# A change to a kernel

A Trainium2 kernel in Tile for eight cores. Each change is traced through the code before it is run; then its result is given, and at the end why.

## The reference

~~~python
import jax, jax.numpy as jnp
from jax import lax
import numpy as np
D_MODEL = 1024
BATCH = 1
SEQ = 2048
DEPTH = 1
HEAD_DIM = 64
ATTN_WIDTH = 3 * D_MODEL // 4
N_ATTN_HEADS = ATTN_WIDTH // HEAD_DIM
CONV_WIDTH = D_MODEL - ATTN_WIDTH
MIX_WIDTH = ATTN_WIDTH + CONV_WIDTH
IN_WIDTH = 4 * ATTN_WIDTH + 4 * CONV_WIDTH
CONV_K = 3
DILATED_PATTERNS = ((128, 1), (512, 4), (2048, 16))
BLOCK = 128
ROPE_THETA = 10000.0
NORM_EPS = 1e-6
kernel_name = "hybrid_dilated_attn_shortconv_layer"
def rmsnorm(x, g):
    xf = x.astype(jnp.float32)
    y = xf * lax.rsqrt(jnp.mean(xf * xf, axis=-1, keepdims=True) + NORM_EPS)
    return (y * g.astype(jnp.float32)).astype(x.dtype)
def rope(t, pos):
    half = t.shape[-1] // 2
    inv_freq = ROPE_THETA ** (-jnp.arange(half, dtype=jnp.float32) * 2.0 / t.shape[-1])
    ang = pos.astype(jnp.float32)[:, None] * inv_freq[None, :]
    cos = jnp.cos(ang)[None, :, None, :]
    sin = jnp.sin(ang)[None, :, None, :]
    tf = t.astype(jnp.float32)
    t1, t2 = tf[..., :half], tf[..., half:]
    out = jnp.concatenate([t1 * cos - t2 * sin, t2 * cos + t1 * sin], axis=-1)
    return out.astype(t.dtype)
def banded_window_attn(q, k, v, window_keys):
    N, L, H, hd = q.shape
    Lp = -(-L // BLOCK) * BLOCK
    padw = ((0, 0), (0, Lp - L), (0, 0), (0, 0))
    q, k, v = jnp.pad(q, padw), jnp.pad(k, padw), jnp.pad(v, padw)
    nb = Lp // BLOCK
    qb = q.reshape(N, nb, BLOCK, H, hd)
    kb = k.reshape(N, nb, BLOCK, H, hd)
    vb = v.reshape(N, nb, BLOCK, H, hd)
    shift = ((0, 0), (1, 0), (0, 0), (0, 0), (0, 0))
    kk = jnp.concatenate([jnp.pad(kb, shift)[:, :-1], kb], axis=2)
    vv = jnp.concatenate([jnp.pad(vb, shift)[:, :-1], vb], axis=2)
    s = jnp.einsum('nbqhd,nbkhd->nbhqk', qb, kk).astype(jnp.float32) * (hd ** -0.5)
    qi = jnp.arange(BLOCK)[:, None]
    kj = jnp.arange(2 * BLOCK)[None, :]
    dist = qi + BLOCK - kj
    key_abs = jnp.arange(nb)[:, None, None] * BLOCK + kj[None] - BLOCK
    valid = (dist >= 0)[None] & (dist <= window_keys)[None] & (key_abs >= 0)
    s = jnp.where(valid[None, :, None], s, -jnp.inf)
    m = jnp.max(s, axis=-1, keepdims=True)
    p = jnp.exp(s - m)
    den = jnp.sum(p, axis=-1, keepdims=True)
    lse = (m + jnp.log(den))[..., 0]
    o = jnp.einsum('nbhqk,nbkhd->nbqhd', (p / den).astype(v.dtype), vv)
    o = o.reshape(N, Lp, H, hd)[:, :L]
    lse = lse.transpose(0, 1, 3, 2).reshape(N, Lp, H)[:, :L]
    return o, lse
def dilated_window_attn(q, k, v, window, dilation):
    B, S, H, hd = q.shape
    L = S // dilation
    def to_res(t):
        return t.reshape(B, L, dilation, H, hd).transpose(0, 2, 1, 3, 4).reshape(B * dilation, L, H, hd)
    o, lse = banded_window_attn(to_res(q), to_res(k), to_res(v), window // dilation)
    o = o.reshape(B, dilation, L, H, hd).transpose(0, 2, 1, 3, 4).reshape(B, S, H, hd)
    lse = lse.reshape(B, dilation, L, H).transpose(0, 2, 1, 3).reshape(B, S, H)
    return o, lse
def causal_depthwise_conv(u, w):
    S = u.shape[1]
    up = jnp.pad(u, ((0, 0), (CONV_K - 1, 0), (0, 0)))
    y = up[:, 0:S] * w[0]
    for j in range(1, CONV_K):
        y = y + up[:, j:j + S] * w[j]
    return y
def setup_float32(seed: int = 0) -> dict:
    key = jax.random.key(0)
    ks = jax.random.split(key, 6)
    x = jax.random.normal(ks[0], (BATCH, SEQ, D_MODEL), jnp.float32)
    norm_pre_g = 1.0 + 0.01 * jax.random.normal(ks[1], (D_MODEL,), jnp.float32)
    w_in = jax.random.normal(ks[2], (D_MODEL, IN_WIDTH), jnp.float32) * D_MODEL ** -0.5
    conv_w = jax.random.normal(ks[3], (CONV_K, CONV_WIDTH), jnp.float32) * CONV_K ** -0.5
    w_out = jax.random.normal(ks[4], (MIX_WIDTH, D_MODEL), jnp.float32) * MIX_WIDTH ** -0.5
    norm_post_g = 1.0 + 0.01 * jax.random.normal(ks[5], (D_MODEL,), jnp.float32)
    return {"x": x, "norm_pre_g": norm_pre_g, "w_in": w_in, "conv_w": conv_w,
            "w_out": w_out, "norm_post_g": norm_post_g}
def reference_float32(x, norm_pre_g, w_in, conv_w, w_out, norm_post_g):
    B, S, _ = x.shape
    pos = jnp.arange(S)
    for _layer in range(DEPTH):
        h = rmsnorm(x, norm_pre_g)
        z = jnp.einsum('bsd,de->bse', h, w_in)
        A, C = ATTN_WIDTH, CONV_WIDTH
        cuts = np.cumsum([A, A, A, A, C, C, C])
        q, k, v, g_attn, c_h, c_b, c_c, g_conv = jnp.split(z, cuts, axis=-1)
        q = rope(q.reshape(B, S, N_ATTN_HEADS, HEAD_DIM), pos)
        k = rope(k.reshape(B, S, N_ATTN_HEADS, HEAD_DIM), pos)
        v = v.reshape(B, S, N_ATTN_HEADS, HEAD_DIM)
        outs, lses = [], []
        for window, dilation in DILATED_PATTERNS:
            o_i, lse_i = dilated_window_attn(q, k, v, window, dilation)
            outs.append(o_i)
            lses.append(lse_i)
        mix_w = jax.nn.softmax(jnp.stack(lses, axis=0), axis=0)
        o = jnp.sum(mix_w[..., None] * jnp.stack(outs, axis=0).astype(jnp.float32), axis=0)
        attn_out = o.astype(x.dtype).reshape(B, S, ATTN_WIDTH) * jax.nn.silu(g_attn)
        conv_out = c_b * causal_depthwise_conv(c_c * c_h, conv_w.astype(x.dtype))
        conv_out = conv_out * jax.nn.silu(g_conv)
        mixed = jnp.concatenate([attn_out, conv_out], axis=-1)
        y = jnp.einsum('bse,ed->bsd', mixed, w_out)
        x = x + rmsnorm(y, norm_post_g)
    return x
_drawn_inputs = setup_float32
def setup_float32(seed=0):
    import zlib
    import numpy as np
    out = dict(_drawn_inputs(seed))
    spreads = {}
    factors = {'norm_pre_g': 3.561, 'norm_post_g': 7.66}
    for name, (base, spread) in spreads.items():
        noise = np.random.default_rng([zlib.crc32(name.encode()), seed]).standard_normal(out[name].shape)
        drawn = base * np.exp(spread * noise) if base else spread * noise
        out[name] = __import__('jax').numpy.asarray(drawn.astype(out[name].dtype))
    for name, factor in factors.items():
        out[name] = (out[name] * factor).astype(out[name].dtype)
    return out
def setup_inputs():
    return {k: jnp.asarray(v).astype(jnp.bfloat16) for k, v in setup_float32(0).items()}
def reference(**inputs):
    out = reference_float32(**{k: v.astype(jnp.float32) for k, v in inputs.items()})
    return jax.tree.map(lambda v: v.astype(jnp.bfloat16), out)
~~~

## The kernel

This version passes the check below.

~~~python
import numpy as np
import ml_dtypes
from concourse import mybir
import concourse.bass as bass
BF = mybir.dt.bfloat16
F32 = mybir.dt.float32
ACTF = mybir.ActivationFunctionType
ALU = mybir.AluOpType
SHIFT = 24.0
LO, HI = float(np.exp(-70.0)), float(np.exp(70.0))
NPBF = ml_dtypes.bfloat16
def input_shard_spec():
    return {}
def _consts():
    pos = np.arange(2048, dtype=np.float64)
    inv = 10000.0 ** (-np.arange(32, dtype=np.float64) * 2.0 / 64)
    ang = inv[:, None] * pos[None, :]
    cos = np.tile(np.cos(ang), (4, 1))
    s = np.sin(ang)
    sin = np.concatenate([-s, s, -s, s], 0)
    cs = np.stack([cos, sin], 1).astype(NPBF)
    perm = np.zeros((128, 128))
    for p in range(128):
        perm[p ^ 32, p] = 1.0
    ident = np.eye(128)
    sq = np.stack([ident, perm], 1).astype(NPBF)
    k = np.arange(128)[:, None]
    mb = np.zeros((2, 128, 192))
    for par in range(2):
        a, i = np.divmod(np.arange(64), 32)
        q = 64 * a + 32 * par + i
        R, c = np.divmod(np.arange(64), 8)
        j4 = 16 * R + 8 * par + c
        R, c = np.divmod(np.arange(16), 2)
        j16 = 4 * R + 2 * par + c
        mb[par, :, 0:64] = k <= q[None]
        mb[par, :, 64:128] = k <= j4[None]
        for t in range(4):
            mb[par, :, 128 + 16 * t:144 + 16 * t] = k <= 32 * t + j16[None]
    mbp = np.zeros((2, 128, 128))
    for par in range(2):
        a, i = np.divmod(np.arange(64), 32)
        q = 64 * a + 32 * par + i
        R, c = np.divmod(np.arange(64), 8)
        j4 = 16 * R + 8 * par + c
        mbp[par, :, 0:64] = k >= q[None]
        mbp[par, :, 64:128] = k >= j4[None]
    maskb = np.concatenate([mb, mbp], 2).astype(NPBF)
    sel = np.zeros((8, 14, 128))
    for i in range(6):
        sel[i, i, 0:64] = 1
        if i >= 4:
            sel[i + 2, i, 64:128] = 1
    for i in range(4):
        for p in range(2):
            sel[2 * i + p, 6 + 2 * i + p, 64:128] = 1
    pair = (np.arange(128)[:, None] % 64 == np.arange(128)[None] % 64).astype(np.float32)
    hm = np.ones((8, 8), np.float32)
    hm[0, 0:2] = 0.0
    return cs, sq, maskb, sel.astype(NPBF), pair, hm
def _exact_consts():
    ang = np.arange(2048, dtype=np.float64)[:, None] * (10000.0 ** (-np.arange(32, dtype=np.float64) * 2.0 / 64))[None]
    c, s = np.cos(ang), np.sin(ang)
    rp = np.concatenate([c, c, -s, s], 1).astype(np.float32)
    qi = np.arange(128)[:, None]
    kj = np.arange(256)[None]
    ok = (qi + 128 - kj >= 0) & (qi + 128 - kj <= 128)
    mk = np.stack([ok, ok & (kj >= 128)], 0)
    return rp, np.where(mk, 0.0, -1e30).astype(np.float32), np.eye(128).astype(NPBF)
def exact_path(tc, ins, out):
    nc = tc.nc
    x = ins["x"][0]
    rp_d, mk_d, id_d = [nc.inline_tensor(a, name=f"ecst{i}") for i, a in enumerate(_exact_consts())]
    qkv = nc.dram_tensor("e_qkv", [2048, 2304], BF)
    gz = nc.dram_tensor("e_gz", [2048, 1280], F32)
    uz = nc.dram_tensor("e_uz", [2050, 256], F32)
    num = nc.dram_tensor("e_num", [3, 2048, 768], F32)
    md = nc.dram_tensor("e_md", [3, 2048, 24], F32)
    with tc.sbuf_pool(name="ec", bufs=1) as ec:
        idn = ec.tile([128, 128], BF, name="e_idn")
        nc.sync.dma_start(out=idn[:], in_=id_d[:, :])
        g8 = ec.tile([128, 1024], BF, name="e_g")
        nc.sync.dma_start(out=g8[:], in_=ins["norm_pre_g"].rearrange("(o d) -> o d", o=1).broadcast_to([128, 1024]))
        gp = ec.tile([128, 1024], BF, name="e_gp")
        nc.sync.dma_start(out=gp[:], in_=ins["norm_post_g"].rearrange("(o d) -> o d", o=1).broadcast_to([128, 1024]))
        cw = ec.tile([128, 3, 256], BF, name="e_cw")
        for j in range(3):
            nc.sync.dma_start(out=cw[:, j, :], in_=ins["conv_w"][j:j + 1, :].broadcast_to([128, 256]))
        mh = ec.tile([128, 1], F32, name="e_mh")
        nc.vector.memset(mh[:], -0.5)
        zr = ec.tile([2, 256], F32, name="e_zr")
        nc.vector.memset(zr[:], 0.0)
        nc.sync.dma_start(out=uz[0:2, :], in_=zr[:])
        def rms(wkp, xt):
            sq = wkp.tile([128, 1024], F32, name="e_sq")
            ss = wkp.tile([128, 1], F32, name="e_ss")
            nc.scalar.activation(sq[:], xt, ACTF.Square, accum_out=ss[:])
            nc.vector.tensor_scalar(ss[:], ss[:], 1.0 / 1024, 1e-6, op0=ALU.mult, op1=ALU.add)
            nc.gpsimd.tensor_tensor(ss[:], ss[:], mh[:], op=ALU.pow)
            return ss
        def silu(wkp, z, n, name):
            th = wkp.tile([128, n], F32, name=name)
            nc.scalar.activation(th[:], z, ACTF.Tanh, scale=0.5)
            nc.vector.tensor_scalar(th[:], th[:], 0.5, 0.5, op0=ALU.mult, op1=ALU.add)
            nc.vector.tensor_tensor(th[:], th[:], z, op=ALU.mult)
            return th
        with tc.sbuf_pool(name="e1", bufs=1) as e1, tc.psum_pool(name="ep1", bufs=2) as ep:
            wi = e1.tile([128, 8, 4096], BF, name="e_wi")
            nc.sync.dma_start(out=wi[:], in_=ins["w_in"].rearrange("(k p) e -> p k e", p=128))
            with tc.For_i(0, 16, 1) as i:
                r0 = i * 128
                xt = e1.tile([128, 1024], BF, name="e_x")
                nc.sync.dma_start(out=xt[:], in_=x[bass.ds(r0, 128), :])
                rp = e1.tile([128, 4, 32], F32, name="e_rp")
                nc.sync.dma_start(out=rp[:], in_=rp_d[bass.ds(r0, 128), :].rearrange("p (a f) -> p a f", a=4))
                rs = rms(e1, xt[:])
                h = e1.tile([128, 1024], BF, name="e_h")
                nc.vector.scalar_tensor_tensor(h[:], xt[:], rs[:], g8[:], op0=ALU.mult, op1=ALU.mult)
                hT = e1.tile([128, 8, 128], BF, name="e_hT")
                for k in range(8):
                    tp = ep.tile([128, 128], BF, name="e_tp")
                    nc.tensor.transpose(tp[:], h[:, 128 * k:128 * k + 128], idn[:])
                    nc.vector.tensor_copy(hT[:, k, :], tp[:])
                z = e1.tile([128, 4096], F32, name="e_z")
                for e in range(8):
                    ps = ep.tile([128, 512], F32, name="e_ps")
                    for k in range(8):
                        nc.tensor.matmul(ps[:], hT[:, k, :], wi[:, k, 512 * e:512 * e + 512], start=(k == 0), stop=(k == 7))
                    nc.scalar.activation(z[:, 512 * e:512 * e + 512], ps[:], ACTF.Copy)
                ro = e1.tile([128, 2304], BF, name="e_ro")
                zv = z[:, 0:1536].rearrange("p (h a f) -> p h a f", a=2, f=32)
                t1 = e1.tile([128, 24, 2, 32], F32, name="e_t1")
                t2 = e1.tile([128, 24, 2, 32], F32, name="e_t2")
                nc.vector.tensor_tensor(t1[:], zv, rp[:, 0:2, :].unsqueeze(1).to_broadcast([128, 24, 2, 32]), op=ALU.mult)
                for a in range(2):
                    nc.vector.tensor_tensor(t2[:, :, a, :], zv[:, :, 1 - a, :], rp[:, 2 + a, :].unsqueeze(1).to_broadcast([128, 24, 32]), op=ALU.mult)
                nc.vector.tensor_tensor(ro[:, 0:1536], t1[:].rearrange("p h a f -> p (h a f)"), t2[:].rearrange("p h a f -> p (h a f)"), op=ALU.add)
                nc.scalar.activation(ro[:, 1536:2304], z[:, 1536:2304], ACTF.Copy)
                nc.sync.dma_start(out=qkv[bass.ds(r0, 128), :], in_=ro[:])
                go = e1.tile([128, 1280], F32, name="e_go")
                nc.vector.tensor_copy(go[:, 0:768], silu(e1, z[:, 2304:3072], 768, "e_s1")[:])
                nc.vector.tensor_tensor(go[:, 768:1024], silu(e1, z[:, 3840:4096], 256, "e_s2")[:], z[:, 3328:3584], op=ALU.mult)
                nc.vector.memset(go[:, 1024:1280], 0.0)
                nc.sync.dma_start(out=gz[bass.ds(r0, 128), :], in_=go[:])
                u = e1.tile([128, 256], F32, name="e_u")
                nc.vector.tensor_tensor(u[:], z[:, 3072:3328], z[:, 3584:3840], op=ALU.mult)
                nc.sync.dma_start(out=uz[bass.ds(r0 + 2, 128), :], in_=u[:])
        for pi, d in enumerate((1, 4, 16)):
            with tc.sbuf_pool(name=f"e2_{d}", bufs=1) as e2, tc.psum_pool(name=f"ep2_{d}", bufs=2) as ep:
                nb = 16 // d
                with tc.For_i(0, 16, 1) as u:
                    res = u // nb
                    blk = u % nb
                    fst = (nb - blk) // nb
                    def rows(t, s, c0, c1):
                        return t[bass.ds(s, 128, d), c0:c1]
                    mk = e2.tile([128, 256], F32, name="e_mk")
                    nc.sync.dma_start(out=mk[:], in_=mk_d[bass.ds(fst, 1), :, :].rearrange("o p f -> p (o f)"))
                    cur = nc.s_assert_within(blk * (128 * d) + res, 0, 2047 - 127 * d, skip_runtime_bounds_check_because="blk < 16 // d and res < d")
                    prv = nc.s_assert_within((blk - 1 + fst) * (128 * d) + res, 0, 2047 - 127 * d, skip_runtime_bounds_check_because="the first block is its own predecessor")
                    qc = e2.tile([128, 2304], BF, name="e_qc")
                    nc.sync.dma_start(out=qc[:], in_=rows(qkv, cur, 0, 2304))
                    kp = e2.tile([128, 1536], BF, name="e_kp")
                    nc.sync.dma_start(out=kp[:], in_=rows(qkv, prv, 768, 2304))
                    nm = e2.tile([128, 768], F32, name="e_nm")
                    mo = e2.tile([128, 24], F32, name="e_mo")
                    for h2 in range(6):
                        tp = ep.tile([128, 3, 128], BF, name="e_tq")
                        for j, src in enumerate((qc[:, 128 * h2:128 * h2 + 128], kp[:, 128 * h2:128 * h2 + 128], qc[:, 768 + 128 * h2:896 + 128 * h2])):
                            nc.tensor.transpose(tp[:, j, :], src, idn[:])
                        qk = e2.tile([128, 3, 128], BF, name="e_qk")
                        nc.vector.tensor_copy(qk[:], tp[:])
                        for hh in range(2):
                            hd = 2 * h2 + hh
                            pr = slice(64 * hh, 64 * hh + 64)
                            sp_ = ep.tile([128, 256], F32, name="e_sp")
                            nc.tensor.matmul(sp_[:], qk[pr, 0, :], qk[pr, 1:3, :].rearrange("p a k -> p (a k)"), start=True, stop=True)
                            s = e2.tile([128, 256], F32, name="e_s")
                            nc.vector.scalar_tensor_tensor(s[:], sp_[:], 0.125, mk[:], op0=ALU.mult, op1=ALU.add)
                            nc.vector.reduce_max(mo[:, hd:hd + 1], s[:], axis=mybir.AxisListType.X)
                            ng = e2.tile([128, 1], F32, name="e_ng")
                            nc.vector.tensor_scalar(ng[:], mo[:, hd:hd + 1], -1.0, None, op0=ALU.mult)
                            p = e2.tile([128, 256], BF, name="e_p")
                            nc.scalar.activation(p[:], s[:], ACTF.Exp, bias=ng[:], accum_out=mo[:, 12 + hd:13 + hd])
                            pt = ep.tile([128, 2, 128], BF, name="e_pt")
                            for j in range(2):
                                nc.tensor.transpose(pt[:, j, :], p[:, 128 * j:128 * j + 128], idn[:])
                            pT = e2.tile([128, 2, 128], BF, name="e_pT")
                            nc.vector.tensor_copy(pT[:], pt[:])
                            op_ = ep.tile([128, 64], F32, name="e_op")
                            nc.tensor.matmul(op_[:], pT[:, 0, :], kp[:, 768 + 64 * hd:832 + 64 * hd], start=True, stop=False)
                            nc.tensor.matmul(op_[:], pT[:, 1, :], qc[:, 1536 + 64 * hd:1600 + 64 * hd], start=False, stop=True)
                            nc.vector.tensor_copy(nm[:, 64 * hd:64 * hd + 64], op_[:])
                    nc.sync.dma_start(out=rows(num[pi], cur, 0, 768), in_=nm[:])
                    nc.sync.dma_start(out=rows(md[pi], cur, 0, 24), in_=mo[:])
        with tc.sbuf_pool(name="e3", bufs=1) as e3, tc.psum_pool(name="ep3", bufs=2) as ep:
            wo = e3.tile([128, 8, 1024], BF, name="e_wo")
            nc.sync.dma_start(out=wo[:], in_=ins["w_out"].rearrange("(k p) d -> p k d", p=128))
            with tc.For_i(0, 16, 1) as i:
                r0 = i * 128
                nm = e3.tile([128, 3, 768], F32, name="e_nm3")
                mo = e3.tile([128, 3, 24], F32, name="e_mo3")
                for pi in range(3):
                    nc.sync.dma_start(out=nm[:, pi, :], in_=num[pi, bass.ds(r0, 128), :])
                    nc.sync.dma_start(out=mo[:, pi, :], in_=md[pi, bass.ds(r0, 128), :])
                go = e3.tile([128, 1280], F32, name="e_go3")
                nc.sync.dma_start(out=go[:], in_=gz[bass.ds(r0, 128), :])
                us = e3.tile([128, 3, 256], F32, name="e_us")
                for j in range(3):
                    nc.sync.dma_start(out=us[:, j, :], in_=uz[bass.ds(r0 + j, 128), :])
                xt = e3.tile([128, 1024], BF, name="e_x3")
                nc.sync.dma_start(out=xt[:], in_=x[bass.ds(r0, 128), :])
                mx = e3.tile([128, 12], F32, name="e_mx")
                nc.vector.tensor_tensor(mx[:], mo[:, 0, 0:12], mo[:, 1, 0:12], op=ALU.max)
                nc.vector.tensor_tensor(mx[:], mx[:], mo[:, 2, 0:12], op=ALU.max)
                w = e3.tile([128, 3, 12], F32, name="e_w")
                D = e3.tile([128, 12], F32, name="e_D")
                t = e3.tile([128, 12], F32, name="e_t")
                for pi in range(3):
                    nc.vector.tensor_tensor(w[:, pi, :], mo[:, pi, 0:12], mx[:], op=ALU.subtract)
                    nc.scalar.activation(w[:, pi, :], w[:, pi, :], ACTF.Exp)
                    if pi == 0:
                        nc.vector.tensor_tensor(D[:], w[:, 0, :], mo[:, 0, 12:24], op=ALU.mult)
                    else:
                        nc.vector.tensor_tensor(t[:], w[:, pi, :], mo[:, pi, 12:24], op=ALU.mult)
                        nc.vector.tensor_tensor(D[:], D[:], t[:], op=ALU.add)
                nc.vector.reciprocal(D[:], D[:])
                o = e3.tile([128, 12, 64], F32, name="e_o")
                for pi in range(3):
                    nc.vector.tensor_tensor(w[:, pi, :], w[:, pi, :], D[:], op=ALU.mult)
                    nv = nm[:, pi, :].rearrange("p (h e) -> p h e", h=12)
                    nc.vector.tensor_tensor(nv, nv, w[:, pi, :].unsqueeze(2).to_broadcast([128, 12, 64]), op=ALU.mult)
                    if pi == 1:
                        nc.vector.tensor_tensor(o[:], nm[:, 0, :].rearrange("p (h e) -> p h e", h=12), nv, op=ALU.add)
                    if pi == 2:
                        nc.vector.tensor_tensor(o[:], o[:], nv, op=ALU.add)
                mix = e3.tile([128, 1024], BF, name="e_mix")
                nc.vector.tensor_tensor(mix[:, 0:768], o[:].rearrange("p h e -> p (h e)"), go[:, 0:768], op=ALU.mult)
                for j in range(3):
                    nc.vector.tensor_tensor(us[:, j, :], us[:, j, :], cw[:, j, :], op=ALU.mult)
                    if j:
                        nc.vector.tensor_tensor(us[:, 0, :], us[:, 0, :], us[:, j, :], op=ALU.add)
                nc.vector.tensor_tensor(mix[:, 768:1024], us[:, 0, :], go[:, 768:1024], op=ALU.mult)
                mT = e3.tile([128, 8, 128], BF, name="e_mT")
                for k in range(8):
                    tp = ep.tile([128, 128], BF, name="e_tp3")
                    nc.tensor.transpose(tp[:], mix[:, 128 * k:128 * k + 128], idn[:])
                    nc.vector.tensor_copy(mT[:, k, :], tp[:])
                y = e3.tile([128, 1024], F32, name="e_y")
                for hf in range(2):
                    ps = ep.tile([128, 512], F32, name="e_ps3")
                    for k in range(8):
                        nc.tensor.matmul(ps[:], mT[:, k, :], wo[:, k, 512 * hf:512 * hf + 512], start=(k == 0), stop=(k == 7))
                    nc.scalar.activation(y[:, 512 * hf:512 * hf + 512], ps[:], ACTF.Copy)
                rs = rms(e3, y[:])
                nc.vector.scalar_tensor_tensor(y[:], y[:], rs[:], gp[:], op0=ALU.mult, op1=ALU.mult)
                ot = e3.tile([128, 1024], BF, name="e_ot")
                nc.vector.tensor_tensor(ot[:], y[:], xt[:], op=ALU.add)
                nc.sync.dma_start(out=out[bass.ds(r0, 128), :], in_=ot[:])
def kernel(tc, ins, outs):
    nc = tc.nc
    out = outs[0][0]
    with tc.sbuf_pool(name="fl", bufs=1) as fl:
        bsum = fl.tile([1, 1], F32, name="bsum")
        bint = fl.tile([1, 1], mybir.dt.int32, name="bint")
        main_path(tc, ins, out, bsum, bint)
        bad = nc.values_load(bint[:], min_val=0, max_val=1)
        with tc.If(bad != 0):
            exact_path(tc, ins, out)
def main_path(tc, ins, out, bsum, bint):
    nc = tc.nc
    x = ins["x"][0]
    w_in, w_out, conv_w = ins["w_in"], ins["w_out"], ins["conv_w"]
    cs_d, sq_d, mb_d, sel_d, pair_d, hm_d = [
        nc.inline_tensor(a, name=f"cst{i}") for i, a in enumerate(_consts())
    ]
    pid = nc.sync.partition_id()
    pidg = nc.gpsimd.partition_id()
    pidv = nc.vector.partition_id()
    parv = (pidv % 2) * 32
    with (
        tc.sbuf_pool(name="sb", bufs=1) as sb,
        tc.sbuf_pool(name="wk", bufs=2) as wk,
        tc.sbuf_pool(name="pp", bufs=4) as pp,
        tc.sbuf_pool(name="w1", bufs=1) as w1,
        tc.psum_pool(name="pm", bufs=2) as pm,
        tc.psum_pool(name="pst", bufs=4) as pst,
        tc.psum_pool(name="po", bufs=1) as po,
    ):
        xo = sb.tile([128, 2, 1024], BF, name="xo")
        for t in range(4):
            nc.sync.dma_start(
                out=xo[64 * (t % 2):64 * (t % 2) + 64, t // 2, :],
                in_=x[bass.ds(pid * 64 + 512 * t, 64), :])
        sq = sb.tile([128, 2, 128], BF, name="sq")
        nc.scalar.dma_start(out=sq[:], in_=sq_d[:, :, :])
        ident = sq[:, 0, :]
        perm = sq[:, 1, :]
        g8 = sb.tile([14, 128], BF, name="g8")
        nc.scalar.dma_start(out=g8[0:8, :], in_=ins["norm_pre_g"].rearrange("(k p) -> k p", k=8))
        nc.scalar.dma_start(out=g8[8:14, :], in_=conv_w.rearrange("j (a p) -> (j a) p", p=128))
        wgc = sb.tile([128, 8, 1792], BF, name="wgc")
        wgc_src = w_in[:, 2304:4096].rearrange("(k p) e -> p k e", p=128)
        for a, b in ((0, 384), (384, 768)):
            nc.sync.dma_start(out=wgc[:, :, a:b], in_=wgc_src[:, :, a:b])
        wqkv = sb.tile([128, 3, 8, 128], BF, name="wqkv")
        offa = nc.s_assert_within(pid * 128 - ((pid + 2) // 8) * 192, 0, 704, skip_runtime_bounds_check_because="pid is in range(8)")
        offb = (pid // 2) * 128 + 64
        for m in (1, 0, 2):
            nc.sync.dma_start(out=wqkv[:, m, :, 0:64],
                              in_=w_in[:, bass.ds(offa + 768 * m, 64)].rearrange("(k p) e -> p k e", p=128))
            nc.sync.dma_start(out=wqkv[:, m, :, 64:128],
                              in_=w_in[:, bass.ds(offb + 768 * m, 64)].rearrange("(k p) e -> p k e", p=128))
        mh = sb.tile([128, 1], F32, name="mh")
        nc.vector.memset(mh[:], -0.5)
        nsh = sb.tile([128, 1], F32, name="nsh")
        nc.vector.memset(nsh[:], -SHIFT)
        one8 = sb.tile([8, 1], F32, name="one8")
        nc.vector.memset(one8[:], 1.0)
        V1 = sb.tile([128, 16, 192], BF, name="V1")
        V4 = sb.tile([128, 16, 192], BF, name="V4")
        V16 = sb.tile([128, 16, 192], BF, name="V16")
        nc.gpsimd.memset(V1[:, :, 64:128], 1.0)
        ss = sb.tile([128, 2], F32, name="ss")
        ho = sb.tile([128, 2, 1024], BF, name="ho")
        nc.scalar.activation(ho[:, 0, :], xo[:, 0, :], ACTF.Square, accum_out=ss[:, 0:1])
        nc.vector.scalar_tensor_tensor(ho[:, 1, :], xo[:, 1, :], 1.0, xo[:, 1, :], op0=ALU.mult, op1=ALU.mult, accum_out=ss[:, 1:2])
        rr = sb.tile([128, 2], F32, name="rr")
        for a in range(2):
            nc.vector.tensor_scalar(rr[:, a:a + 1], ss[:, a:a + 1], 1.0 / 1024, 1e-6, op0=ALU.mult, op1=ALU.add)
            nc.gpsimd.tensor_tensor(rr[:, a:a + 1], rr[:, a:a + 1], mh[:], op=ALU.pow)
            nc.vector.tensor_scalar(ho[:, a, :], xo[:, a, :], rr[:, a:a + 1], None, op0=ALU.mult)
        gps = pst.tile([128, 14], BF, name="s")
        nc.tensor.transpose(gps[:], g8[:], ident[0:14, 0:14])
        gT = sb.tile([128, 8], F32, name="gT")
        nc.vector.tensor_copy(gT[:], gps[:, 0:8])
        cwT = sb.tile([128, 6], F32, name="cwT")
        nc.vector.tensor_scalar(cwT[:], gps[:, 8:14], 0.5, None, op0=ALU.mult)
        hT = sb.tile([128, 8, 4, 66], BF, name="hT")
        for a in range(2):
            for k4 in range(2):
                tp = pst.tile([128, 4, 128], BF, name="s")
                for kk in range(4):
                    k = 4 * k4 + kk
                    nc.tensor.transpose(tp[:, kk, :], ho[:, a, 128 * k:128 * k + 128], ident)
                for kk in range(4):
                    k = 4 * k4 + kk
                    o_ = hT[:, k, 2 * a:2 * a + 2, 2:66]
                    i_ = tp[:, kk, :].rearrange("p (t i) -> p t i", t=2)
                    if kk % 2 == 0:
                        nc.vector.tensor_scalar(o_, i_, gT[:, k:k + 1], None, op0=ALU.mult)
                    else:
                        nc.scalar.activation(o_, i_, ACTF.Copy, scale=gT[:, k:k + 1])
        ev = [sb.tile([128, 8, 512], BF, name=f"ev{t}") for t in range(4)]
        rc = [sb.tile([128, 8, 64], BF, name=f"rc{t}") for t in range(4)]
        dn = [sb.tile([8, 96], BF, name=f"dn{t}") for t in range(4)]
        bad8 = sb.tile([1, 8, 4], BF, name="bad8")
        badc = sb.tile([8, 4], F32, name="badc")
        gat = [nc.dram_tensor(f"gatd{t}", [128, 8, 512], BF) if t < 2 else sb.tile([128, 8, 512], BF, name=f"gat{t}") for t in range(4)]
        with tc.collective(replica_groups=[list(range(8))],
                           shared_outs=[e[:] for e in ev + rc + dn + gat + [bad8]], sems=13) as cc:
            for t in range(4):
                n = cc.remote_dma_broadcast_einops(ev[t][:], hT[:, :, t, 2:66], remote_sem=cc.sems[t],
                                                   repeat="R p k f -> S p k (R f)")
                cc.wait_inc(cc.sems[t], n, acquire=[ev[t][:]])
            with tc.issue_after(cc.last_trigger.ins):
                xh = sb.tile([8, 1024], BF, name="xh")
                nc.gpsimd.dma_start(out=xh[0:2, :], in_=x[bass.ds((pidg * 64 + 2046) % 2048, 2), :])
                for t in range(1, 4):
                    nc.gpsimd.dma_start(out=xh[2 * t:2 * t + 2, :], in_=x[bass.ds(pidg * 64 + (512 * t - 2), 2), :])
                hm = sb.tile([8, 1], F32, name="hm")
                nc.gpsimd.dma_start(out=hm[:], in_=hm_d[bass.ds(pidg, 1), :].rearrange("o p -> p o"))
                cs = sb.tile([128, 2, 2048], BF, name="cs")
                nc.gpsimd.dma_start(out=cs[:], in_=cs_d[:, :, :])
                mb = sb.tile([128, 320], BF, name="mb")
                nc.gpsimd.dma_start(out=mb[:], in_=mb_d[bass.ds(pidg % 2, 1), :, :].rearrange("o p f -> p (o f)"))
                for a, b in ((768, 1280), (1280, 1792)):
                    nc.gpsimd.dma_start(out=wgc[:, :, a:b], in_=wgc_src[:, :, a:b])
                sel = sb.tile([8, 14, 128], BF, name="sel")
                nc.gpsimd.dma_start(out=sel[:], in_=sel_d[:, :, :])
                pair = sb.tile([128, 128], F32, name="pair")
                nc.gpsimd.dma_start(out=pair[:], in_=pair_d[:, :])
                wo = sb.tile([128, 8, 1024], BF, name="wo")
                nc.gpsimd.dma_start(out=wo[:], in_=w_out.rearrange("(k p) d -> p k d", p=128))
                gp = sb.tile([128, 512], BF, name="gp")
                xr = sb.tile([128, 4, 512], BF, name="xr")
                for h in range(2):
                    nc.gpsimd.dma_start(out=gp[64 * h:64 * h + 64, :],
                                        in_=ins["norm_post_g"][512 * h:512 * h + 512].rearrange("(o d) -> o d", o=1).broadcast_to([64, 512]))
                    nc.gpsimd.dma_start(out=xr[64 * h:64 * h + 64, :, :],
                                        in_=x.rearrange("(t n) d -> n t d", t=4)[bass.ds(pidg * 64, 64), :, 512 * h:512 * h + 512])
            ssh = sb.tile([8, 1], F32, name="ssh")
            hh = sb.tile([8, 1024], BF, name="hh")
            rh = sb.tile([8, 1], F32, name="rh")
            def halo():
                nc.scalar.activation(hh[:], xh[:], ACTF.Square, accum_out=ssh[:])
                nc.vector.tensor_scalar(rh[:], ssh[:], 1.0 / 1024, 1e-6, op0=ALU.mult, op1=ALU.add)
                nc.gpsimd.tensor_tensor(rh[:], rh[:], mh[0:8, :], op=ALU.pow)
                nc.vector.tensor_scalar(hh[:], xh[:], rh[:], hm[:], op0=ALU.mult, op1=ALU.mult)
                tph = pst.tile([128, 8, 8], BF, name="s")
                for k in range(8):
                    nc.tensor.transpose(tph[:, k, :], hh[:, 128 * k:128 * k + 128], ident[0:8, 0:8])
                nc.vector.tensor_tensor(hT[:, :, :, 0:2], tph[:].rearrange("p k (t i) -> p k t i", t=4),
                                        gT[:].unsqueeze(2).unsqueeze(3).to_broadcast([128, 8, 4, 2]), op=ALU.mult)
            sg = sb.tile([128, 6, 256], BF, name="sg")
            hTo = hT[:, :, :, 2:66]
            def silu2(dst, ps):
                th = w1.tile([128, 256], F32, name="th")
                nc.scalar.activation(th[:], ps, ACTF.Tanh, scale=0.5)
                nc.vector.scalar_tensor_tensor(dst, th[:], 1.0, ps, op0=ALU.add, op1=ALU.mult)
            def gate(i):
                ps = pm.tile([128, 512], F32, name="mm")
                for k in range(8):
                    nc.tensor.matmul(ps[:, 0:256], wgc[:, k, 128 * i:128 * i + 128], hTo[:, k], start=(k == 0), stop=(k == 7))
                silu2(sg[:, i, :], ps[:, 0:256])
            cv = sb.tile([128, 2, 256], BF, name="cv")
            def conv(a):
                def proj(c, halo):
                    ps = pm.tile([128, 512], F32, name="mm")
                    n = 264 if halo else 256
                    for k in range(8):
                        nc.tensor.matmul(ps[:, 0:n], wgc[:, k, 768 + 256 * c + 128 * a:768 + 256 * c + 128 * a + 128],
                                         hT[:, k] if halo else hTo[:, k], start=(k == 0), stop=(k == 7))
                    return ps[:, 0:n]
                ch = proj(0, True)
                chs = w1.tile([128, 264], F32, name="chs")
                nc.scalar.activation(chs[:], ch, ACTF.Copy)
                c_c = proj(2, True)
                u = w1.tile([128, 4, 66], F32, name="u")
                nc.vector.tensor_tensor(u[:].rearrange("p t i -> p (t i)"), chs[:], c_c, op=ALU.mult)
                y = w1.tile([128, 4, 64], F32, name="y")
                nc.vector.tensor_scalar(y[:], u[:, :, 0:64], cwT[:, a:a + 1], None, op0=ALU.mult)
                for j in (1, 2):
                    nc.vector.scalar_tensor_tensor(y[:], u[:, :, j:j + 64], cwT[:, 2 * j + a:2 * j + a + 1], y[:], op0=ALU.mult, op1=ALU.add)
                cb = proj(1, False)
                y2 = w1.tile([128, 256], F32, name="y2")
                nc.vector.tensor_tensor(y2[:], y[:].rearrange("p t i -> p (t i)"), cb, op=ALU.mult)
                gc = proj(3, False)
                sgc = w1.tile([128, 256], F32, name="sgc")
                silu2(sgc[:], gc)
                nc.vector.tensor_tensor(cv[:, a, :], y2[:], sgc[:], op=ALU.mult)
            K = sb.tile([128, 2048], BF, name="K")
            Qs = [sb.tile([128, 512], BF, name=f"Q{t}") for t in range(4)]
            def proj_pieces(t):
                def pr(m):
                    ps = pm.tile([128, 512], F32, name="mm")
                    for k in range(8):
                        nc.tensor.matmul(ps[:], wqkv[:, m, k, :], ev[t][:, k, :], start=(k == 0), stop=(k == 7))
                    z = wk.tile([128, 512], BF, name="z")
                    nc.scalar.activation(z[:], ps[:], ACTF.Copy)
                    t1 = wk.tile([128, 512], BF, name="t1")
                    nc.vector.tensor_tensor(t1[:], z[:], cs[:, 0, 512 * t:512 * t + 512], op=ALU.mult)
                    return z, t1
                def rot(z, t1):
                    pr_ = pm.tile([128, 512], F32, name="mm")
                    nc.tensor.matmul(pr_[:], perm, z[:], start=True, stop=True)
                    t2 = wk.tile([128, 512], BF, name="t2")
                    nc.vector.tensor_tensor(t2[:], pr_[:], cs[:, 1, 512 * t:512 * t + 512], op=ALU.mult)
                    return t1, t2
                zk = pr(1)
                yield
                pv = pm.tile([128, 512], F32, name="mm")
                def vv(j):
                    for k in range(8):
                        nc.tensor.matmul(pv[:, 128 * j:128 * j + 128], ev[t][:, k, 128 * j:128 * j + 128], wqkv[:, 2, k, :],
                                         start=(k == 0), stop=(k == 7))
                vv(0)
                vv(1)
                yield
                vv(2)
                vv(3)
                v1v = V1[:, 4 * t:4 * t + 4, :].rearrange("p b (c e) -> p b c e", c=3)[:, :, 0::2, :]
                nc.vector.tensor_copy(v1v, pv[:].rearrange("p (b c e) -> p b c e", b=4, c=2))
                for j in range(4):
                    src = V1[:, 4 * t + j, :]
                    d4 = V4[32 * j:32 * j + 32, 4 * t:4 * t + 4, :]
                    d16 = V16[32 * t + 8 * j:32 * t + 8 * j + 8, :, :]
                    nc.sync.dma_start(out=d4, in_=src)
                    nc.sync.dma_start(out=d16, in_=src)
                t1, t2 = rot(*zk)
                nc.vector.tensor_tensor(K[:, 512 * t:512 * t + 512], t1[:], t2[:], op=ALU.add)
                yield
                zq = pr(0)
                yield
                t1, t2 = rot(*zq)
                Q = Qs[t]
                nc.vector.tensor_tensor(Q[0:64, :], t1[0:64, :], t2[0:64, :], op=ALU.add)
                nc.vector.tensor_tensor(
                    Q[64:128, 0:256].rearrange("p (r i) -> p r i", r=8),
                    t1[64:128, :].rearrange("p (r i) -> p r i", r=8)[:, :, bass.ds(parv, 32)],
                    t2[64:128, :].rearrange("p (r i) -> p r i", r=8)[:, :, bass.ds(parv, 32)], op=ALU.add)
                yield
            def attn_pieces(t):
                Q = Qs[t]
                oA = po.tile([128, 512], F32, name="oA")
                oB = po.tile([128, 256], F32, name="oB")
                first = [True, True]
                QA, QB, KA, KB = Q[0:64, :], Q[64:128, :], K[0:64, :], K[64:128, :]
                def scores(blocks, nA, m, base, cm, moff):
                    n, nB = len(blocks), nA // 2
                    sA = pst.tile([128, 512], F32, name="s")
                    sB = pst.tile([128, 256], F32, name="s")
                    for i, (ks, vt, qa, qb) in enumerate(blocks):
                        nc.tensor.matmul(sA[0:m, nA * i:nA * i + nA], KA[:, ks], QA[:, qa], start=True, stop=True)
                        nc.tensor.matmul(sB[0:m, nB * i:nB * (i + 1)], KB[:, ks], QB[:, qb], start=True, stop=True)
                    pA = pp.tile([128, 512], BF, name="pA")
                    pB = pp.tile([128, 256], BF, name="pB")
                    nc.scalar.activation(pA[0:m, 0:nA * n], sA[0:m, 0:nA * n], ACTF.Exp, scale=0.125, bias=nsh[0:m, :])
                    a = pA[0:m, 0:n * nA].rearrange("p (b q) -> p b q", b=n)
                    nc.gpsimd.affine_select(a, a, pattern=[[0, n], [-cm, nA]], compare_op=ALU.is_ge, fill=0.0, base=base, channel_multiplier=cm)
                    nc.scalar.activation(pB[0:m, 0:nB * n], sB[0:m, 0:nB * n], ACTF.Exp, scale=0.125, bias=nsh[0:m, :])
                    b = pB[0:m, 0:n * nB].rearrange("p (b q) -> p b q", b=n)
                    nc.vector.tensor_tensor(b, b, mb[0:m, moff:moff + nB].unsqueeze(1).to_broadcast([m, n, nB]), op=ALU.mult)
                    return pA, pB
                def pvs(p, blocks, nA, m):
                    pA, pB = p
                    for i, (ks, vt, qa, qb) in enumerate(blocks):
                        nc.tensor.matmul(oA[:, qa], vt[0:m, 0:128], pA[0:m, nA * i:nA * i + nA], start=first[0], stop=False, skip_group_check=True)
                        first[0] = False
                    for i, (ks, vt, qa, qb) in enumerate(blocks):
                        nc.tensor.matmul(oB[:, qb], vt[0:m, 64:192], pB[0:m, nA // 2 * i:nA // 2 * (i + 1)], start=first[1], stop=False, skip_group_check=True)
                        first[1] = False
                S_ = slice
                c0 = 4 * t
                def d1(bs, d):
                    return [(S_(128 * (b - d), 128 * (b - d) + 128), V1[:, b - d, :], S_(128 * (b - c0), 128 * (b - c0) + 128), S_(64 * (b - c0), 64 * (b - c0) + 64)) for b in bs]
                def d4(tk):
                    return [(S_(512 * tk + r, 512 * tk + 512, 4), V4[:, 4 * tk + r, :], S_(r, 512, 4), S_(r, 256, 4)) for r in range(4)]
                jobs = [(d1(range(c0, c0 + 4), 0), 128, 128, 0, -1, 0),
                        (d1(range(max(c0, 1), c0 + 4), 1), 128, 128, 0, 1, 192)]
                if t:
                    jobs.append((d4(t - 1), 128, 128, 0, 1, 256))
                jobs.append((d4(t), 128, 128, 0, -1, 64))
                jobs.append(([(S_(r, 512 * (t + 1), 16), V16[:, r, :], S_(r, 512, 16), S_(r, 256, 16)) for r in range(16)], 32, 32 * (t + 1), 32 * t, -1, 128 + 16 * t))
                ps = {}
                for i in range(len(jobs) + 2):
                    if i < len(jobs):
                        ps[i] = scores(*jobs[i])
                    if i >= 2:
                        pvs(ps.pop(i - 2), *jobs[i - 2][:3])
                    if i >= 1:
                        yield
                tA = wk.tile([128, 512], BF, name="tA")
                tB = wk.tile([128, 256], BF, name="tB")
                nc.vector.tensor_copy(tA[:], oA[:])
                nc.scalar.activation(tB[:], oB[:], ACTF.Copy)
                s_ = cc.sems[4 + t]
                n = cc.remote_dma_broadcast_einops(rc[t][0:64], tA[0:64, :], remote_sem=s_, rearrange="R p (S f) -> S p R f")
                n += cc.remote_dma_broadcast_einops(dn[t][:, 0:64], tA[64:65, :], remote_sem=s_, rearrange="R p (S f) -> S (R p) f")
                n += cc.remote_dma_broadcast_einops(rc[t][64:128, 0:4, :].rearrange("p a (b f) -> p (a b) f", b=2), tB[64:128, :], remote_sem=s_, rearrange="R p (S f) -> S p R f")
                n += cc.remote_dma_broadcast_einops(dn[t][:, 64:96], tB[0:1, :], remote_sem=s_, rearrange="R p (S f) -> S (R p) f")
                cc.wait_inc(s_, n, acquire=[rc[t][:], dn[t][:]])
                yield
            def out_pieces(t):
                cl = wk.tile([8, 96], BF, name="cl")
                nc.vector.tensor_scalar(cl[:], dn[t][:], LO, HI, op0=ALU.max, op1=ALU.min)
                nc.vector.scalar_tensor_tensor(cl[:], cl[:], 1.0, dn[t][:], op0=ALU.mult, op1=ALU.not_equal, accum_out=badc[:, t:t + 1])
                if t == 3:
                    bp = pm.tile([1, 4], F32, name="mm")
                    nc.tensor.matmul(bp[:], one8[:], badc[:], start=True, stop=True)
                    bs = sb.tile([1, 4], BF, name="bs")
                    nc.vector.tensor_copy(bs[:], bp[:])
                    n = cc.remote_dma_broadcast_einops(bad8[:], bs[:], remote_sem=cc.sems[12], repeat="R p f -> S p R f")
                    cc.wait_inc(cc.sems[12], n, acquire=[bad8[:]])
                    nc.vector.tensor_reduce(bsum[:], bad8[:].rearrange("p r f -> p (r f)"), axis=mybir.AxisListType.X, op=ALU.add)
                    nc.vector.tensor_scalar(bint[:], bsum[:], 0.0, None, op0=ALU.is_gt)
                rd = wk.tile([8, 96], F32, name="rd")
                nc.vector.reciprocal(rd[:], dn[t][:])
                rdb = wk.tile([8, 96], BF, name="rdb")
                nc.vector.tensor_scalar(rdb[:], rd[:], 0.5, None, op0=ALU.mult)
                rb = pm.tile([128, 6, 64], F32, name="mm")
                for i in range(6):
                    nc.tensor.matmul(rb[:, i, :], sel[:, i, :], rdb[:, 0:64], start=True, stop=(i >= 4), skip_group_check=True)
                    if i < 4:
                        for p in range(2):
                            nc.tensor.matmul(rb[:, i, 32 * p:32 * p + 32], sel[:, 6 + 2 * i + p, :], rdb[:, 64:96], start=False, stop=(p == 1), skip_group_check=True)
                nc.vector.tensor_copy(rc[t][64:128, 4:6, :], rc[t][0:64, 6:8, :])
                m1 = wk.tile([128, 6, 64], BF, name="m1")
                nc.vector.tensor_tensor(m1[:], rc[t][:, 0:6, :], sg[:, :, 64 * t:64 * t + 64], op=ALU.mult)
                mx = wk.tile([128, 6, 64], BF, name="mx")
                nc.vector.tensor_tensor(mx[:], m1[:], rb[:], op=ALU.mult)
                yield
                yp = pm.tile([128, 512], F32, name="mm")
                for i in (6, 7, 0, 1, 2, 3, 4, 5):
                    lhs = mx[:, i, :] if i < 6 else cv[:, i - 6, 64 * t:64 * t + 64]
                    for h in range(2):
                        nc.tensor.matmul(yp[64 * h:64 * h + 64, :], lhs, wo[:, i, 512 * h:512 * h + 512], start=(i == 6), stop=(i == 5), skip_group_check=True)
                yc = wk.tile([128, 512], F32, name="yc")
                nc.vector.tensor_copy(yc[:], yp[:])
                jk = w1.tile([128, 512], BF, name="jk")
                sy = wk.tile([128, 1], F32, name="sy")
                nc.scalar.activation(jk[:], yp[:], ACTF.Square, accum_out=sy[:])
                yield
                p1 = pst.tile([128, 1], F32, name="s")
                nc.tensor.matmul(p1[:], pair[:], sy[:], start=True, stop=True)
                ry = wk.tile([128, 1], F32, name="ry")
                nc.vector.tensor_scalar(ry[:], p1[:], 1.0 / 1024, 1e-6, op0=ALU.mult, op1=ALU.add)
                nc.gpsimd.tensor_tensor(ry[:], ry[:], mh[:], op=ALU.pow)
                f1 = w1.tile([128, 512], F32, name="f1")
                nc.vector.scalar_tensor_tensor(f1[:], yc[:], ry[:], gp[:], op0=ALU.mult, op1=ALU.mult)
                fo = wk.tile([128, 512], BF, name="fo")
                nc.vector.tensor_tensor(fo[:], f1[:], xr[:, t, :], op=ALU.add)
                n = cc.remote_dma_broadcast_einops(gat[t][:], fo[:], remote_sem=cc.sems[8 + t], repeat="R p f -> S p R f")
                cc.wait_inc(cc.sems[8 + t], n, acquire=[gat[t][:]])
                for h in range(2):
                    nc.sync.dma_start(out=out[512 * t:512 * t + 512, 512 * h:512 * h + 512].rearrange("(r i) d -> i r d", i=64),
                                      in_=gat[t][64 * h:64 * h + 64])
                yield
            def zipped(*gens):
                gens = list(gens)
                while gens:
                    for g in list(gens):
                        try:
                            next(g)
                        except StopIteration:
                            gens.remove(g)
            with tc.manual_schedule(engines={mybir.EngineType.PE}):
                for i in range(6):
                    gate(i)
                zipped(proj_pieces(0))
                zipped(attn_pieces(0), proj_pieces(1))
                halo()
                conv(0)
                conv(1)
                zipped(attn_pieces(1), proj_pieces(2), out_pieces(0))
                zipped(attn_pieces(2), proj_pieces(3), out_pieces(1))
                zipped(attn_pieces(3), out_pieces(2))
                zipped(out_pieces(3))
~~~

## The check

Each version is built for the chip and then run in the instruction-level simulator with its race detector on. The run must end, and the outputs must be finite and agree with the reference within bounds. A version can fail by a data race, a semaphore race, a deadlock, NaN or inf, wrong values, a read of memory that it has not written, or a refusal by the build. The simulator fills memory that was never written with NaN and refuses most reads of bytes that still belong to an earlier tile. Tile gives a tile its slot at its first write; tiles of one tag take their slots in the order in which the code first writes them, while other ready work may be reordered; a deadlock over slots is found when the kernel is built.

## Change 1, to the kernel above

~~~diff
--- before.py
+++ after.py
@@ -6,9 +6,9 @@
 F32 = mybir.dt.float32
 ACTF = mybir.ActivationFunctionType
 ALU = mybir.AluOpType
-SHIFT = 24.0
-LO, HI = float(np.exp(-70.0)), float(np.exp(70.0))
 NPBF = ml_dtypes.bfloat16
+SHIFT = 150.0
+LO, HI = float(NPBF(np.exp(-70.0))), float(NPBF(np.exp(70.0)))
 def input_shard_spec():
     return {}
 def _consts():
@@ -554,7 +554,8 @@
             def out_pieces(t):
                 cl = wk.tile([8, 96], BF, name="cl")
                 nc.vector.tensor_scalar(cl[:], dn[t][:], LO, HI, op0=ALU.max, op1=ALU.min)
-                nc.vector.scalar_tensor_tensor(cl[:], cl[:], 1.0, dn[t][:], op0=ALU.mult, op1=ALU.not_equal, accum_out=badc[:, t:t + 1])
+                ne = wk.tile([8, 96], BF, name="ne")
+                nc.vector.scalar_tensor_tensor(ne[:], cl[:], 1.0, dn[t][:], op0=ALU.mult, op1=ALU.not_equal, accum_out=badc[:, t:t + 1])
                 if t == 3:
                     bp = pm.tile([1, 4], F32, name="mm")
                     nc.tensor.matmul(bp[:], one8[:], badc[:], start=True, stop=True)
@@ -565,7 +566,7 @@
                     nc.vector.tensor_reduce(bsum[:], bad8[:].rearrange("p r f -> p (r f)"), axis=mybir.AxisListType.X, op=ALU.add)
                     nc.vector.tensor_scalar(bint[:], bsum[:], 0.0, None, op0=ALU.is_gt)
                 rd = wk.tile([8, 96], F32, name="rd")
-                nc.vector.reciprocal(rd[:], dn[t][:])
+                nc.vector.reciprocal(rd[:], cl[:])
                 rdb = wk.tile([8, 96], BF, name="rdb")
                 nc.vector.tensor_scalar(rdb[:], rd[:], 0.5, None, op0=ALU.mult)
                 rb = pm.tile([128, 6, 64], F32, name="mm")
~~~

### Trace

1. Hunks.
 - Constants: `SHIFT` goes from 24 to 150, and `LO, HI` become bf16-rounded floats placed after `NPBF`. `nsh`, the exponent bias, and the clamp bounds change.
 - `out_pieces`: the comparison writes a new tag `ne` (`wk`, [8,96] BF) instead of overwriting `cl`; `badc[:, t:t + 1]` is unchanged.
 - The reciprocal reads `cl`, not `dn[t]`.
 - No semaphore, PSUM tag or DMA changes.

2. Names. `NPBF = ml_dtypes.bfloat16` stands above its first use. exp(-70) is about 4e-31 and exp(70) about 2.5e30, both normal in bf16. An in-range `dn` value therefore passes the clamp and compares equal, and a clipped value differs.

3. What does 150 do to the scores? `h` carries the pre-norm factor 3.561, so q and k have spread near 3.6 and the scaled score near 12.7. Row maxima are a few tens, rarely beyond 90. The Exp argument is then around -120 for a typical row, which is below the fp32 range, so `pA` and `pB` are zero and `dn` is zero. The first row, with one key of score near zero, certainly gives zero. Hence `cl` = LO, `ne` = 1 there, and `badc` is positive.

4. Flag route. For t = 3, `one8` times `badc` sums eight partitions; each column counts at most 96*8 = 768, and bf16 rounding keeps it positive. All eight cores broadcast `bs` into `bad8`, `bsum` > 0, and `bint` = 1 within `min_val=0, max_val=1`. Each core sees the same eight entries, so every core enters `tc.If(bad != 0)`. The result now rests on `exact_path`.

5. Does the main path raise inf or NaN first? With `dn` = 0 the old reciprocal would give inf, and 0*inf would give NaN. The new line reads `cl` >= LO, so `rd` is at most 2.5e30 and `rdb` half of that. The `sel` matmuls multiply it by 0 or 1, finite. `rc` is zero or tiny, so `mx` stays finite. `yp` keeps the conv part, and `ry` has 1e-6 added. That closes it.

6. `ne` space. Two slots add 384 bytes per partition. Totals: `sb` about 171,712, `wk` 20,480, `pp` 6,144, `w1` 9,280, `fl` 64, together 207,680 against about 212,800 (about 208 KiB). It fits, with about 5,100 left. `ne` has one writer and no reader, so its slot frees at once; `cl` now lasts until `reciprocal` on the same engine, and nothing waits in a circle.

7. `exact_path`, first loop. i = 0, 7, 15 gives r0 = 0, 896, 1920. z slices match the reference split: gate 2304, c_h 3072, c_b 3328, c_c 3584, g_conv 3840. Rope multiplies by c,c and adds the swapped half times -s,s: right. `uz` rows r0+2 onward hold u; rows 0 and 1 hold zeros; the last row is 2049. PSUM is two tags of two banks.

8. Second loop. d = 1: u = 0 gives fst = 1, mask 1, prv = cur = 0; u = 7 gives fst = 0, prv = 768; u = 15 gives cur = 1920. d = 4: u = 15 gives res 3, blk 3, cur 1539 = 2047 - 508. d = 16: nb = 1, fst always 1, cur = u. Bounds hold. The d = 1 own-predecessor keys are masked by -1e30, which Exp turns to 0; the diagonal is always valid. Four PSUM tags of two banks make exactly eight. `kp` V begins at 768 and `qc` V at 1536: right.

9. Third loop. `w` = exp(m - mx), D sums w*den and is at least 1, and `o` is weighted by w/D: the reference mix. Conv uses `uz` rows r0+j with `cw[:, j]`: right. All columns of `nm`, `mo`, `go`, `us` are written before use. Rounding is of the kind in the main path or milder.

10. Does anything leave the exact path unordered with the main path? `out` is written first from `gat` and then by `ot`; both are traced accesses of one tensor, and the semaphores come from the dependency tracking. Reused SBUF waits on releases of the earlier tiles; every remote arrival has a `cc.wait_inc` with its `acquire`. The loops' back edge drains and barriers, covering single-buffered tiles and DRAM scratch. How the simulator times the longer run is not shown.

11. Weighing. The fallback is now taken on every core, and its indices and formulas reproduce the reference. The riskiest new access is the exact path's rewrite of `out` and of main-path SBUF, closed by tracked dependencies; the NaN risk is closed by `nc.vector.reciprocal(rd[:], cl[:])`. Forecast: it passes, with residual doubt in the newly executed branch.

Verdict before the run: it passes the check (chance of passing: 82 in 100).

### Result

The version passed the check.

## Why change 1 passed

A near version produced NaN or inf:

~~~text
concourse.bass_interp.WorkerFailure: Worker process crashed during simulation: 1 (exit code 1), 2 (exit code 1), 3 (exit code 1), 5 (exit code 1), 6 (exit code 1), 7 (exit code 1)
Worker 1 raised bass_rust.NonfiniteError: rd_821 has 767 nonfinite elements, 99.86979166666666%
(The other workers' errors are in this exception's `raised`, and on stderr.)
~~~

From that version to this one:

~~~diff
--- before.py
+++ after.py
@@ -7,7 +7,7 @@
 ACTF = mybir.ActivationFunctionType
 ALU = mybir.AluOpType
+NPBF = ml_dtypes.bfloat16
 SHIFT = 150.0
-LO, HI = float(np.exp(-70.0)), float(np.exp(70.0))
-NPBF = ml_dtypes.bfloat16
+LO, HI = float(NPBF(np.exp(-70.0))), float(NPBF(np.exp(70.0)))
 def input_shard_spec():
     return {}
@@ -555,5 +555,6 @@
                 cl = wk.tile([8, 96], BF, name="cl")
                 nc.vector.tensor_scalar(cl[:], dn[t][:], LO, HI, op0=ALU.max, op1=ALU.min)
-                nc.vector.scalar_tensor_tensor(cl[:], cl[:], 1.0, dn[t][:], op0=ALU.mult, op1=ALU.not_equal, accum_out=badc[:, t:t + 1])
+                ne = wk.tile([8, 96], BF, name="ne")
+                nc.vector.scalar_tensor_tensor(ne[:], cl[:], 1.0, dn[t][:], op0=ALU.mult, op1=ALU.not_equal, accum_out=badc[:, t:t + 1])
                 if t == 3:
                     bp = pm.tile([1, 4], F32, name="mm")
@@ -566,5 +567,5 @@
                     nc.vector.tensor_scalar(bint[:], bsum[:], 0.0, None, op0=ALU.is_gt)
                 rd = wk.tile([8, 96], F32, name="rd")
-                nc.vector.reciprocal(rd[:], dn[t][:])
+                nc.vector.reciprocal(rd[:], cl[:])
                 rdb = wk.tile([8, 96], BF, name="rdb")
                 nc.vector.tensor_scalar(rdb[:], rd[:], 0.5, None, op0=ALU.mult)
~~~

`SHIFT = 150.0` makes nearly every exponential in the main path underflow, so almost every entry of `dn[t]` is zero or too small for a finite reciprocal. This is where the version could most easily break: the main path still normalises before the fallback runs. `nc.vector.reciprocal(rd[:], cl[:])` keeps it right, because `cl` was clamped to at least `LO`, so `rd` stays at or below about 2.5e30 and later products stay finite. The separate tile `ne` is part of this: had the comparison still overwritten `cl`, the reciprocal would have read 0 or 1 flags.

The near version divided by `dn[t]` directly. Its message, `rd_821 has 767 nonfinite elements`, names that tile: 767 of 8 × 96 = 768, so one denominator was large enough for a finite reciprocal. The deciding rule comes from code and message: the checker can stop at a non-finite intermediate, even one that `exact_path` would make irrelevant.

Clipped entries then make `badc` positive, the flags go to all cores, `bint` becomes 1, and `tc.If(bad != 0)` runs `exact_path`. That path subtracts the row maximum, does not use `SHIFT`, and rewrites `out`.

The trace in hindsight. Step 5 decided it: it tied finiteness to the clamped reciprocal and predicted the inf that the near version met. Steps 4 and 7 to 9 carried the rest, since the output depends on the fallback. One reason in step 3 is too strong: the first row's only key has a score of the same spread, near 12.7, as any other, so it is not "near zero" and does not "certainly" give zero; it underflows because a score would have to exceed about 46 for `Exp` to leave anything at a shift of 150. The conclusion of that step holds. Recounted: 207,680 bytes with about 5,100 left, `cur` 1539 at d = 4, last `uz` row 2049, eight PSUM banks in the second loop. Step 3's "typical" fits 767 of 768. The result settles step 10's doubt about ordering and the longer run for the simulator only; a run on a chip is not run. Step 10 rested on dependency tracking that is not printed.

To carry over. When a change drives a fast path out of range so that a fallback takes over, check that every intermediate of the abandoned path stays finite, in particular that a reciprocal reads the clamped tile and that the range test does not overwrite it.
